# A change to a kernel

A Trainium2 kernel in Tile. Each change is traced through the code before it is run; then its result is given, and at the end why.

## The inputs

From the reference program:

~~~python
D_MODEL = 1024
BATCH = 1
SEQ = 2048
DEPTH = 1
DEC_BATCH = 8
DEC_SEQ = 1
PAST_LEN = 4096
PAGE_SIZE = 128
HEAD_DIM = 64
N_HEADS = D_MODEL // HEAD_DIM
KV_HEADS = N_HEADS // 4
GROUP = N_HEADS // KV_HEADS
Q_W = N_HEADS * HEAD_DIM
KV_W = KV_HEADS * HEAD_DIM
WINDOW = 128
BLK = WINDOW
N_BUCKETS = 32
MAX_EXACT = N_BUCKETS // 2
MAX_DIST = WINDOW
ATT_SCALE = HEAD_DIM ** -0.5
RNN_W = D_MODEL
N_BLOCKS = 16
BLOCK_W = RNN_W // N_BLOCKS
CONV_W = 4
LRU_C = 8.0
EPS = 1e-6
NEG = -1e30
SPLITS = (Q_W, KV_W, KV_W, Q_W, RNN_W, RNN_W, D_MODEL, D_MODEL)
IN_W = sum(SPLITS)
kernel_name = 'hybrid_swa_sink_rglru_gated_merge_step'
_drawn_inputs = setup_inputs
def setup_inputs(seed: int = 0) -> dict:
    key = jax.random.key(seed)
    ks = jax.random.split(key, 28)
    f32 = jnp.float32
    nrm = lambda k, s, sc: jax.random.normal(k, s, f32) * sc
    W = min(WINDOW, PAST_LEN)
    a8 = jax.random.uniform(ks[22], (DEPTH, RNN_W), f32, minval=0.9, maxval=0.999)
    s = a8 ** (1.0 / LRU_C)
    lam = jnp.log(s) - jnp.log1p(-s)
    return {
        'x_prompt': nrm(ks[0], (BATCH, SEQ, D_MODEL), 1.0),
        'x_sample': nrm(ks[1], (DEC_BATCH, DEC_SEQ, D_MODEL), 1.0),
        'cache_k': nrm(ks[2], (DEPTH, DEC_BATCH, W, KV_HEADS, HEAD_DIM), 1.0),
        'cache_v': nrm(ks[3], (DEPTH, DEC_BATCH, W, KV_HEADS, HEAD_DIM), 1.0),
        'state_conv': nrm(ks[4], (DEPTH, DEC_BATCH, CONV_W - 1, RNN_W), 1.0),
        'state_h': nrm(ks[5], (DEPTH, DEC_BATCH, RNN_W), 0.5),
        'c_prompt': nrm(ks[6], (BATCH, D_MODEL), 1.0),
        'c_sample': nrm(ks[7], (DEC_BATCH, D_MODEL), 1.0),
        'rel_table': nrm(ks[8], (N_BUCKETS, N_HEADS), 0.5),
        'norm_g': 1.0 + nrm(ks[9], (DEPTH, D_MODEL), 0.02),
        'w_ada': nrm(ks[10], (DEPTH, D_MODEL, 3 * D_MODEL), 0.5 * D_MODEL ** -0.5),
        'b_ada': nrm(ks[11], (DEPTH, 3 * D_MODEL), 0.01),
        'w_in': nrm(ks[12], (DEPTH, D_MODEL, IN_W), D_MODEL ** -0.5),
        'q_norm_g': 1.0 + nrm(ks[13], (DEPTH, HEAD_DIM), 0.02),
        'k_norm_g': 1.0 + nrm(ks[14], (DEPTH, HEAD_DIM), 0.02),
        'sinks': nrm(ks[15], (DEPTH, N_HEADS), 0.5),
        'w_conv': nrm(ks[16], (DEPTH, CONV_W, RNN_W), CONV_W ** -0.5),
        'b_conv': nrm(ks[17], (DEPTH, RNN_W), 0.01),
        'w_rg_a': nrm(ks[18], (DEPTH, N_BLOCKS, BLOCK_W, BLOCK_W), BLOCK_W ** -0.5),
        'b_rg_a': nrm(ks[19], (DEPTH, RNN_W), 0.01),
        'w_rg_x': nrm(ks[20], (DEPTH, N_BLOCKS, BLOCK_W, BLOCK_W), BLOCK_W ** -0.5),
        'b_rg_x': nrm(ks[21], (DEPTH, RNN_W), 0.01),
        'lru_lambda': lam,
        'w_proj_attn': nrm(ks[23], (DEPTH, Q_W, D_MODEL), Q_W ** -0.5),
        'w_proj_rnn': nrm(ks[24], (DEPTH, RNN_W, D_MODEL), RNN_W ** -0.5),
        'w_out': nrm(ks[25], (DEPTH, D_MODEL, D_MODEL), D_MODEL ** -0.5),
    }
def setup_inputs(seed=0):
    import zlib
    import numpy as np
    out = dict(_drawn_inputs(seed))
    spreads = {}
    factors = {'rel_table': 4.781,
     'norm_g': 3.062,
     'b_ada': 2.823,
     'q_norm_g': 8.0,
     'k_norm_g': 2.911,
     'sinks': 64.0,
     'b_rg_a': 43.23,
     'b_rg_x': 28.704,
     'b_conv': 4.168}
    for name, (base, spread) in spreads.items():
        noise = np.random.default_rng([zlib.crc32(name.encode()), seed]).standard_normal(out[name].shape)
        drawn = base * np.exp(spread * noise) if base else spread * noise
        out[name] = __import__('jax').numpy.asarray(drawn.astype(out[name].dtype))
    for name, factor in factors.items():
        out[name] = (out[name] * factor).astype(out[name].dtype)
    return out
~~~

## The kernel

This version passes the check below. Parts that the changes do not touch are left out, as marked.

~~~python
import heapq
import math
from contextlib import ExitStack
import numpy as np
import concourse.bass as bass
import concourse.tile as tile
from concourse import mybir
from concourse.masks import make_identity
from concourse._compat import with_exitstack
F32 = mybir.dt.float32
F32R = mybir.dt.float32r
I32 = mybir.dt.int32
# ... lines 13 to 33 left out
def tile_hybrid_step(ctx: ExitStack, tc: tile.TileContext, x_prompt, x_sample, cache_k, cache_v, state_conv,
# ... lines 35 to 66 left out
    class Ring:
        def __init__(self, pool, tag, n):
            self.pool, self.tag, self.idle, self.held = pool, tag, list(range(n)), {}
        def get(self, shape, dt=F32):
            i = self.idle.pop(0)
# ... lines 72 to 76 left out
    def free(*ts):
        for t in ts:
            r = rings[id(t) in rings[1].held]
            r.idle.append(r.held.pop(id(t))[1])
# ... lines 81 to 329 left out
    def phase_h(line, t0):
        def group(g, t0):
# ... lines 332 to 343 left out
            for i in range(4):
                line.on(t0 + 2 * i, LOAD, lambda i=i: load(i))
                line.on(t0 + 4 + 2 * i, CHAIN, lambda i=i: rms_rows([xts[i][:, h * 512:(h + 1) * 512] for h in range(2)], P))
            for f in range(KT):
                line.on(t0 + 11 + f, SIDE, lambda f=f: turn(f))
        for g in range(2):
            group(g, t0 + 12 * g)
# ... lines 351 to 406 left out
    def phase_kv(s, hT, sa, kT, vt, wk, wv, start, tts, side, attn):
# ... lines 408 to 417 left out
        def evac(ps, tt):
            pend.append(k_tile(s, tt, ps, kT))
            next(pend[-1])
            v_tile(s, tt, ps[:, 256:512], vt)
        def flush(n):
            while len(pend) > n:
                next(pend.pop(0))
        next(attn)
        for tt, ps in start:
            evac(ps, tt)
        for tt in tts[:-2]:
# ... lines 429 to 433 left out
            next(side, None)
            next(side, None)
# ... lines 436 to 438 left out
        for tt, ps in two:
            half(ps, tt, 0)
            flush(0)
            next(side, None)
        drop(wk[0:4] + wv[0:4])
        next(attn)
# ... lines 445 to 451 left out
    def phase_attn(s, hT, sa, kT, vt, chunks, line):
# ... lines 453 to 596 left out
        N = len(seq)
# ... lines 598 to 608 left out
        def ga_half(n):
# ... lines 610 to 635 left out
            if c == len(chunks) - 1:
                drop(wga.pop(f))
# ... lines 638 to 640 left out
        want = [4, 6] + [2 * nt] * (N - 2)
        order = [((0, 0, 2 * N - 1)[n], 0, 2, "g", f, 0, h) for n, f in enumerate(GA) for h in range(2)]
# ... lines 643 to 648 left out
        def prefetch(most=2):
            while loads and len(raws) < most:
                kind, n, r = loads.pop(0)
                raws.append(q_raw(n, r) if kind == "q" else ga_raw(n))
        def weights(i, end):
            while order and order[0][:2] <= (i, end):
                kind, n, _, h = order.pop(0)[3:]
                dst = (wqs if kind == "q" else wga).setdefault(n, [])
                dst.extend(split_raw(raws[0], 256 if kind == "q" else 128, halves=(h,)))
                if h == 1:
                    if s == 1 and kind == "g":
                        raw = [r_.rearrange("p (k c) -> p k c", c=128) for r_ in raws[0]]
                        gsm.append(samples_gemm([raw[k // 4][:, k % 4, :] for k in range(KT)], P, hsF,
                                                (sgaS if n < KT else maS)[:, n % KT:n % KT + 1, :], PG,
                                                PT))
                        next(gsm[-1])
                    raws.pop(0)
                    prefetch()
        hdone, gsm = 0, []
# ... lines 668 to 676 left out
        pinned[0] = True
        weights(-1, 1)
        ps_, ss_, qn_, qk_, c_, sm_, lt_ = {}, {}, {}, {}, {}, {}, {}
        for i in range(N + 2):
            gsm_ready = len(gsm)
            def fill(n):
                nonlocal hdone
                while hdone < n:
                    evac = ga_half(hdone)
                    if evac:
                        evac()
                    hdone += 1
            def slot(n):
                if N - 3 <= i <= N:
                    line.emit(4 * (i - N - 1) + n)
            if 2 <= i:
                lt_[i - 2] = [stage_b4(*x) for x in sm_.pop(i - 2)]
            if 1 <= i <= N:
                ub, tb = seq[i - 1]
                if tb == 0 and ub % 2 == 0:
                    mbs[ub // 2] = S([8, P])
                    ld.dma_start(mbs[ub // 2], Md[:, ub // 2 * 8:ub // 2 * 8 + 8])
            slot(0)
            if i < N:
                u, tp = seq[i]
                ps_[i] = PG()
                gemm_a(ps_[i], wqs[u], hT, 2 * tp * P, 0)
            elif i == N:
                fill(nh - 3)
            else:
                line.emit(0)
            if 1 <= i <= N:
                qk_[i - 1] = stage_b1(ub, tb, qn_.pop(i - 1))
            weights(2 * i + 1, 1)
            slot(1)
            if i < N:
                if s == 1 and tp == 1:
                    next(smp[u])
                if pend:
                    next(pend.pop(0))
                gemm_a(ps_[i], wqs[u], hT, (2 * tp + 1) * P, 1)
                if pend:
                    next(pend.pop(0))
                if tp == 3:
                    drop(wqs.pop(u))
                if s == 1 and tp == 1:
                    next(smp[u])
                sq = stage_a1(ps_[i])
            elif i == N:
                fill(nh - 2)
            else:
                line.emit(1)
            if 2 <= i:
                t2 = seq[i - 2][1]
                c_[i - 2] = [stage_c1(2 * t2 + t, lt) for t, lt in enumerate(lt_.pop(i - 2))]
            if 1 <= i <= N:
                lts = [stage_b0(ub) for _ in range(2)]
            if 2 <= i:
                c_[i - 2] = [fn() for fn in c_[i - 2]]
            if i < N:
                ss_[i] = stage_a3(sq)
                if s == 1 and tp == 2:
                    next(smp[u])
            if i == N + 1:
                line.emit(2)
            if 1 <= i <= N:
                lps = stage_b2(ub, tb, *qk_.pop(i - 1))
            if 2 <= i:
                u2, t2 = seq[i - 2]
                po = stage_c2(u2, c_.pop(i - 2))
                if u2 == 3:
                    free(vt[1][t2])
            slot(2)
            if 1 <= i <= N:
                sm_[i - 1] = [stage_b3(ub, 2 * tb, lps[0], lts[0])]
            if i < N:
                qn_[i] = stage_a2(ps_.pop(i), ss_.pop(i))
            if 2 <= i and u2 > 0:
                stage_c3(u2, t2, po)
            if 1 <= i <= N:
# ... lines 757 to 762 stand in the diff
            if 2 <= i and t2 == 3:
                for f in (2 * u2, 2 * u2 + 1):
                    st.dma_start(yad[s, f], ya[f])
# ... lines 766 to 774 stand in the diff
            free(sa)
        free(*vt[0])
        yield
    def sample_attn():
        def window(cache, i, c):
            bb, Gp = c // 2, c % 2
            t = Tt([4, P])
            for r0, r1 in ((0, 112), (112, 127)):
                ld.dma_start(t[r0:r1].rearrange("p b (g d) -> p b g d", g=2),
                             cache[0, 4 * bb:4 * bb + 4, r0 + 1:r1 + 1, 2 * Gp:2 * Gp + 2, :]
                             .rearrange("b t g d -> t b g d"))
            ld.dma_start(t[127:128], knd[4 * bb:4 * bb + 4, i, Gp * P:(Gp + 1) * P].unsqueeze(0))
            return t
        kw = [window(cache_k, 0, 0)]
        bs = H([2, P])
        G_.memset(bs, 0.0)
        sks = M([2])
        G_.memset(sks, 0.0)
        for b4 in range(4):
            r = slice(b4 * 32, b4 * 32 + 8)
            ld.dma_start(bs[r], Ed[:, 0:P].rearrange("(G r) w -> r G w", G=2))
            ld.dma_start(sks[r], sinks[0].rearrange("(G r) -> r G", G=2))
        yield
        yield
        yield
        lp = PT().rearrange("p (c k) -> p c k", c=4)
        for c in range(4):
            bb, Gp = c // 2, c % 2
            if c < 3:
                kw.append(window(cache_k, 0, c + 1))
            ps = PT()
            for b in range(4):
                T_.transpose(ps[:, b * P:(b + 1) * P], kw[c][:, b, :], ident)
            free(kw[c])
            kt = Tt([4, P])
            V.tensor_copy(kt, ps.rearrange("p (b k) -> p b k", b=4))
            qd = H([4, 32])
            G_.memset(qd, 0.0)
            for gg in range(2):
                r = slice(gg * 64, gg * 64 + 64)
                V.tensor_copy(qd[r, :, gg * 4:gg * 4 + 4],
                              qsT[r, Gp * 4:Gp * 4 + 4, 4 * bb:4 * bb + 4].rearrange("p j b -> p b j"))
            yield
            for b in range(4):
                T_.matmul(lp[32 * b:32 * b + 32, c, :], qd[:, b, :], kt[:, b, :], start=True, stop=True)
            free(kt)
            yield
        G_.tensor_scalar(sks, sks, -1.0, None, op0=ALU.mult)
        lt = Tt([4, 129])
        nmx, sm = M([4]), M([4])
        for c in range(4):
            V.tensor_copy(lt[:, c, 128:129], sks[:, c % 2:c % 2 + 1])
            V.tensor_tensor_reduce(lt[:, c, 0:P], lp[:, c, :], bs[:, c % 2, :], scale=1.0,
                                   scalar=sks[:, c % 2:c % 2 + 1], op0=ALU.add, op1=ALU.min,
                                   accum_out=nmx[:, c:c + 1])
        for c in range(4):
            A.activation(lt[:, c, :], lt[:, c, :], AF.Exp, bias=nmx[:, c:c + 1], scale=-1.0, accum_out=sm[:, c:c + 1])
        yield
        V.reciprocal(sm, sm)
        V.tensor_tensor(lt[:, :, 0:P], lt[:, :, 0:P], sm.unsqueeze(2).broadcast_to([P, 4, P]), op=ALU.mult)
        vw = [window(cache_v, 1, 0)]
        yield
        yield
        ps = PT()
        for c in range(4):
            T_.transpose(ps[:, c * P:(c + 1) * P], lt[:, c, 0:P], ident)
        free(lt)
        pT = Tt([4, P])
        V.tensor_copy(pT, ps.rearrange("p (c r) -> p c r", c=4))
        yield
        po = PT()
        for c in range(4):
            if c < 3:
                vw.append(window(cache_v, 1, c + 1))
            for b in range(4):
                T_.matmul(po[32 * b:32 * b + 32, c * P:(c + 1) * P], pT[:, c, 32 * b:32 * b + 32], vw[c][:, b, :],
                          start=True, stop=True)
            free(vw[c])
            yield
        free(pT)
        on = Tt([4, P])
# ... lines 856 to 873 left out
    EVAC, SIDE, SPLIT, FORM, CHAIN, LATE, STORE, LOAD = range(8)
    class Line:
        def __init__(self):
            self.mm, self.ev, self.now, self.cnt = [], {}, -99, 0
        def on(self, t, rank, fn):
            self.cnt += 1
            heapq.heappush(self.ev.setdefault(max(t, self.now), []), (rank, self.cnt, fn))
# ... lines 881 to 897 left out
        def steps(self, gen, ts, rank):
            for t in ts:
                self.on(t, rank, lambda: next(gen, None))
    def samples_at(line, t, q, n, xF, dst, done=None):
# ... lines 902 to 910 left out
        def copy():
            mn = H([256])
            A.copy(mn[:, :n], box.pop()[:, :n])
            box.append(mn)
        def back():
            mn = box.pop()
# ... lines 917 to 920 left out
        def reduce():
            ps = box.pop()
# ... lines 923 to 934 left out
    class Fast:
        def __init__(self, line, F, src, evac, samples=None, base=None, late=False):
# ... lines 937 to 947 left out
        def mm(self, n):
# ... lines 949 to 958 left out
            free(*self.W.pop(wn))
            if self.final:
                free(*self.F[xn])
        def place(self, s):
# ... lines 963 to 1001 left out
            def add(i, j, bn):
                x, t = part.pop((i, j))
# ... lines 1004 to 1015 left out
            line.on(s[3] + 1, EVAC, lambda: keep(1, 1, "Y"))
            line.on(s[4] + 1, EVAC, lambda: add(1, 1, "X"))
            line.on(s[5] + 1, EVAC, lambda: add(0, 1, "Y"))
            line.on(s[6] + 1, EVAC, last)
    class Plain:
        ORDER = ((0, 0), (0, 1), (1, 0), (1, 1))
        def __init__(self, line, x, load, evac, samples=None, order=ORDER):
            self.line, self.x, self.load, self.evac, self.samples, self.order = line, x, load, evac, samples, order
            self.q, self.W, self.bank, self.gone, self.early = {}, {}, {}, {}, 0
        def mm(self, n):
            h, c = self.order[n]
            if h == 0:
                self.bank[c] = PG()
            ps = self.bank[c]
            for k in range(4):
                wh, wl = (t[:, k, :] for t in self.W[h])
                xh, xl = (self.x[4 * h + k][c][:, i, :] for i in range(2))
                T_.matmul(ps, wh, xh, start=(h == 0 and k == 0), stop=False)
                T_.matmul(ps, wh, xl, start=False, stop=False)
                T_.matmul(ps, wl, xh, start=False, stop=(h == 1 and k == 3))
            if h not in [o[0] for o in self.order[n + 1:]]:
                free(*self.W.pop(h))
            if (h, c) in self.gone:
                free(*(self.x[4 * h + k][c] for k in range(4)))
        def place(self, s):
            line, q = self.line, self.q
            def load(h):
                q[h] = Tt([4, P])
                self.load(q[h], h)
            def split(h):
                self.W[h] = Tt([4, P], F32R), Tt([4, P], F32R)
                split_to(*self.W[h], q[h])
                free(q[h])
            for h in range(2):
                n = min(n for n in range(4) if self.order[n][0] == h)
                line.on(s[n] - self.early - LOADS, LOAD, lambda h=h: load(h))
                line.on(s[n] - self.early - AHEAD, SPLIT, lambda h=h: split(h))
            if self.samples:
                xF, dst, done = self.samples
                samples_at(line, s[0] - self.early - AHEAD, lambda k, i: q[k // 4][:, k % 4, :], P, xF, dst, done)
            for n, (h, c) in enumerate(self.order):
                if h == 1:
                    line.on(s[n] + 1, EVAC, lambda c=c: self.evac(c, self.bank.pop(c)))
    def stages(s, hT, hT1=None, side=None):
        line = Line()
        seq = []
        def sample(*a):
            return a if s == 1 else None
        def chunk(d, f, j):
            return d[s, f, :, j * 512:(j + 1) * 512]
        def in_cols(c0):
            return lambda t, i, j: ld.dma_start(t, w_in[0][j * 512:(j + 1) * 512, c0 + i * P:c0 + (i + 1) * P]
                                                .rearrange("(k p) c -> p k c", p=P))
        F = {n: [hT[k0 + k][c] for k in range(4)] for n, k0, c in (("x11", 0, 0), ("x21", 4, 0), ("x22", 4, 1))}
        F.update({n: [None] * 4 for n in ("T1", "T2", "T3", "T4")})
        def forms_of_h(k, t0):
            x = {}
            def load():
                for n, f, c in (("x11", k, 0), ("x12", k, 1), ("x22", k + 4, 1), ("x21", k + 4, 0)):
                    x[n] = Tt([512])
                    ld.dma_start(x[n], chunk(hd, f, c))
            def sub(e, a, b, o):
                e.tensor_tensor(x[o], x[a], x[b], op=ALU.subtract)
            def split(n, src):
                F[n][k] = S([2, 512], F32R)
                split_to(F[n][k][:, 0, :], F[n][k][:, 1, :], x[src])
            def before():
                sub(V, "x12", "x11", "x11")
                x["T2"] = Tt([512])
                sub(V, "x22", "x11", "T2")
            def first():
                split("T2", "T2")
                sub(G_, "x22", "x12", "x12")
                sub(G_, "x21", "T2", "x21")
                free(x["x22"], x["T2"])
            def second():
                split("T1", "x11")
                split("T3", "x12")
                free(x["x11"], x["x12"])
            def third():
# ... lines 1096 to 1102 stand in the diff
        def store_tanh(dst, f, j, x, t):
            if t is None:
                t = Tt([512])
                A.activation(t, x, AF.Tanh, scale=0.5)
                x = t
            else:
                line.after(0, LATE, lambda: A.activation(x, x, AF.Tanh, scale=0.5))
            def store():
                st.dma_start(chunk(dst, f, j), x)
                free(t)
            line.after(1, STORE, store)
        def tanh_S(d):
            return lambda: A.activation(d, d, AF.Tanh, scale=0.5)
        def merge(off, p, dst, dstS):
            d = dstS[:, 2 * p:2 * p + 2, :]
            return Fast(line, F, in_cols(off + 256 * p), lambda i, j, x, t: store_tanh(dst, 2 * p + i, j, x, t),
                        sample(hsF, d, tanh_S(d)))
        def load_cols(w, c0):
            def load(t, h):
                ld.dma_start(t, w[h * 512:(h + 1) * 512, c0:c0 + P].rearrange("(k p) c -> p k c", p=P))
            return load
        m1 = Plain(line, hT, load_cols(w_in[0], OFF_MA + P), lambda c, ps: store_tanh(tmad, 1, c, ps, None),
                   sample(hsF, maS[:, 1:2, :], tanh_S(maS[:, 0:2, :])))
        m1.gone, m1.early = {(0, 1)}, 2
        mr0 = merge(OFF_MR, 0, tmd, mrS)
        mr0.early = 3
        def attn_gate(p):
            def load(t, i, j):
                f = 2 * p + i
                for gg in range(2):
                    c = OFF_GA + gg * 256 + f // 4 * 512 + f % 4 * 64
                    ld.dma_start(t[:, :, gg * 64:gg * 64 + 64], w_in[0][j * 512:(j + 1) * 512, c:c + 64]
                                 .rearrange("(k p) c -> p k c", p=P))
            def evac(i, j, x, t):
                y = chunk(yad, 2 * p + i, j)
                th, yt = Tt([512]), Tt([512])
                ld.dma_start(yt, y)
                def tanh():
                    A.activation(th, x, AF.Tanh, scale=0.5)
                def silu():
                    V.scalar_tensor_tensor(th, th, 1.0, x, op0=ALU.add, op1=ALU.mult)
                    if t is not None:
                        free(t)
                def mult():
                    V.tensor_tensor(th, th, yt, op=ALU.mult)
                    free(yt)
                def store():
                    st.dma_start(y, th)
                    free(th)
                if t is None:
                    tanh()
                    line.after(0, LATE, silu)
                else:
                    line.after(0, LATE, tanh)
                    line.after(1, EVAC, silu)
                line.after(1, CHAIN, mult)
                line.after(2, STORE, store)
            return Fast(line, F, load, evac, sample(hsF, sgaS[:, 2 * p:2 * p + 2, :], None))
        ga1 = attn_gate(1)
        seq += [(m1, 0), (m1, 1), (mr0, 0), (m1, 2), (m1, 3), (ga1, 0), (mr0, 1), (ga1, 1)]
# ... lines 1163 to 1169 stand in the diff
                seq.extend([(a, n), (b, n)])
            return t0
        def rnn(p):
            fs = (2 * p, 2 * p + 1)
            fsl = slice(2 * p, 2 * p + 2)
            xr, wg, gt, smp = {}, {}, {}, {}
            def xr_evac(i, j, x, t):
                f = fs[i]
                if t is None:
                    t = Tt([516])
                    A.copy(t[:, 3:515], x)
                xr[i, j] = t
                if j == 0:
                    line.after(0, CHAIN, lambda: V.tensor_copy(t[:, 0:3], XC[:, f, :]))
                if (i, 1 - j) in xr:
                    a, b = xr[i, 0], xr[i, 1]
                    line.after(0, CHAIN, lambda: V.tensor_copy(b[:, 0:3], a[:, 512:515]))
                    line.after(0, CHAIN, lambda: V.tensor_copy(XC[:, f, :], b[:, 512:515]))
            def gr_evac(i, j, x, t):
                th = Tt([512])
                def first():
                    A.activation(th, x, AF.Tanh, scale=0.5)
                def second():
                    V.scalar_tensor_tensor(th, th, 1.0, x, op0=ALU.add, op1=ALU.mult)
                    if t is not None:
                        free(t)
                def store():
                    st.dma_start(chunk(sgd, fs[i], j), th)
                    free(th)
                if t is None:
                    first()
                    line.after(0, LATE, second)
                else:
                    line.after(0, LATE, first)
                    line.after(1, EVAC, second)
                line.after(2, STORE, store)
            def gate_weights(i):
                for g, w in enumerate((w_rg_a, w_rg_x)):
                    for b in range(2):
                        ld.dma_start(wgr[i][b * 64:b * 64 + 64, g, b * 64:b * 64 + 64], w[0, 2 * fs[i] + b])
            def gate_split(i):
                wg[i] = H([2, P], F32R), H([2, P], F32R)
                split_to(*wg[i], wgr[i])
            def chain(i, j, c):
                f = fs[i]
                v = gt[i, j] = {}
                def conv():
                    x = xr[i, j]
                    t = v["x"] = Tt([512])
                    A.activation(t, x[:, 0:512], AF.Identity, scale=VT[:, 32 + f:33 + f], bias=VT[:, 64 + f:65 + f])
                    for k in range(1, 4):
                        V.scalar_tensor_tensor(t, x[:, k:k + 512], VT[:, 32 + 8 * k + f:33 + 8 * k + f], t,
                                               op0=ALU.mult, op1=ALU.add)
                    free(x)
                def split():
                    v["h"], v["l"] = Tt([512], F32R), Tt([512], F32R)
                    split_to(v["h"], v["l"], v["x"])
                def gates():
                    wgh, wgl = wg[i]
                    for g in range(2):
                        ps = v[g] = PT()
                        T_.matmul(ps, wgh[:, g, :], v["h"], start=True, stop=False)
                        T_.matmul(ps, wgh[:, g, :], v["l"], start=False, stop=False)
                        T_.matmul(ps, wgl[:, g, :], v["h"], start=False, stop=True)
                    free(v["h"], v["l"])
                def tanhs():
                    for g, n in enumerate("ri"):
                        v[n] = Tt([512])
                        A.activation(v[n], v[g], AF.Tanh, scale=0.5, bias=ba2[:, 8 * g + f:8 * g + f + 1])
                def exps():
                    v["a"] = Tt([512])
                    A.activation(v["a"], v["r"], AF.Exp, scale=c4[:, 8 + f:9 + f], bias=c4[:, 8 + f:9 + f])
                    A.activation(v["r"], v["r"], AF.Tanh, scale=c4[:, f:f + 1], bias=c4[:, f:f + 1])
                    V.scalar_tensor_tensor(v["i"], v["i"], 1.0, v["x"], op0=ALU.add, op1=ALU.mult)
                    free(v["x"])
                def square():
                    v["s"] = Tt([512])
                    A.activation(v["s"], v["a"], AF.Square)
                def under():
                    V.scalar_tensor_tensor(v["r"], v["s"], 1.0, v["r"], op0=ALU.add, op1=ALU.mult)
# ... lines 1250 to 1324 left out
            t0 = pair(ux, ug)
            c = {(0, 0): t0 + 12, (0, 1): t0 + 15, (1, 0): t0 + 22, (1, 1): t0 + 25}
# ... lines 1327 to 1346 left out
        def load_split(src, x, k, c, t, ahead):
# ... lines 1348 to 1356 left out
            line.on(t, FORM, split)
# ... lines 1358 to 1369 left out
        def pa(f):
# ... lines 1371 to 1383 left out
            t0 = len(seq)
            seq.extend((u, n) for n in range(4))
            for c in range(2):
                line.on(t0 + c, LOAD, lambda c=c: load(c))
# ... lines 1388 to 1394 left out
        def pr(f):
# ... lines 1396 to 1406 left out
            def store(c):
                t1 = ts.pop(c)[0]
# ... lines 1409 to 1416 left out
            t0 = len(seq)
            if f < KT - 2:
                seq.extend((u, n) for n in range(4))
            for c in range(2):
                line.on(t0 + (c - 1 if f < KT - 2 else 4 * c + f - KT), LOAD, lambda c=c: load(c))
# ... lines 1422 to 1434 left out
        def forms_of_out(k, t0):
# ... lines 1436 to 1462 left out
            for t, fn in ((0, load), (5, scale), (7, first), (8, second), (9, third)):
                line.on(t0 + t, LOAD if fn is load else FORM, fn)
            for name, src, t in (("T1", "x11", -7), ("T3", "x12", -5), ("x22", "x22", -3), ("T4", "x21", 2)):
                line.on(pr_end + t + k // 2, FORM, lambda name=name, src=src: (split(name, src), free(x[src])))
# ... lines 1467 to 1469 left out
        def out(u):
# ... lines 1471 to 1485 left out
            return Fast(line, O, src, evac, base=lambda i, j: x.pop((i, j)), late=u < 2), load
        for u in range(0, 4, 2):
            (a, la), (b, lb) = out(u), out(u + 1)
            t0 = pair(a, b)
            for n, i, j in ((0, 0, 0), (2, 0, 1), (3, 1, 1), (6, 1, 0)):
                for t, fn in ((t0 + 2 * n, la), (t0 + 2 * n + 1, lb)):
# ... lines 1492 to 1494 left out
        def samples_out(u):
            q = {}
            t0 = pr_end + 1 + 5 * u
# ... lines 1498 to 1503 left out
            line.on(t0 - 4, LOAD, load)
            samples_at(line, t0, lambda k, i: q[k // 2][:, k % 2, i * P:(i + 1) * P], 256, mgF, z,
                       lambda: V.tensor_tensor(o, z, g[:, :, 0:NS], op=ALU.mult))
            line.on(t0, LATE, lambda: free(*q.values()))
# ... lines 1508 to 1541 left out
    def reload_h(line, hT, k, c, t):
# ... lines 1543 to 1551 left out
        line.on(t, FORM, split)
# ... lines 1553 to 1704 left out
    for f in range(KT + 2):
# ... lines 1706 to 1729 left out
        if f == 4:
            next(rest)
        if f in (5, 6):
            next(table)
# ... lines 1734 to 1738 left out
    next(rest)
# ... lines 1740 to 1782 left out
    line = stages(0, hT, hT1, side)
# ... lines 1784 to 1787 left out
    line = stages(1, hT1)
# ... lines 1789 to 1816 left out
~~~

## The check

Each version is built for the chip and then run in the instruction-level simulator with its race detector on. The run must end, and the outputs must be finite and agree with the reference within bounds. A version can fail by a data race, a semaphore race, a deadlock, NaN or inf, wrong values, a read of memory that it has not written, or a refusal by the build. The simulator fills memory that was never written with NaN and refuses most reads of bytes that still belong to an earlier tile. Tile gives a tile its slot at its first write; tiles of one tag take their slots in the order in which the code first writes them, while other ready work may be reordered; a deadlock over slots is found when the kernel is built.

## Change 1, to the kernel above

~~~diff
--- before.py
+++ after.py
@@ -757,6 +757,10 @@
                 sm_[i - 1].append(stage_b3(ub, 2 * tb + 1, lps[1], lts[1]))
                 if ub % 2 and tb == 3:
                     free(mbs.pop(ub // 2), *kT[ub // 2])
+            if i == N:
+                if gsm:
+                    next(gsm.pop(0))
+                slot(3)
             fill(want[i] if i < N else nh)
             if 2 <= i and u2 == 0:
                 stage_c3(u2, t2, po)
@@ -766,9 +770,10 @@
                     free(ya.pop(f))
             if s == 1 and i < N and tp > 1:
                 next(smp[u])
-            if gsm and gsm_ready:
+            if gsm and gsm_ready and i != N:
                 next(gsm.pop(0))
-            slot(3)
+            if i != N:
+                slot(3)
         for g in gsm:
             next(g)
         if sa is not None:
@@ -1096,7 +1101,7 @@
                 split("T4", "x21")
                 free(x["x21"])
             line.on(t0 - 4, LOAD, load)
-            line.on(t0 - 1, FORM, before)
+            line.on(max(t0 - 1, -1), FORM, before)
             line.on(t0, FORM, first)
             line.on(t0 + 1, FORM, second)
             line.on(max(t0 + 2, 3), FORM, third)
@@ -1163,7 +1168,7 @@
         for n in range(2, 7):
             seq += [(mr0, n), (ga1, n)]
         for k in range(4):
-            forms_of_h(k, (0, 2, 4, 6)[k])
+            forms_of_h(k, (-1, 1, 3, 5)[k])
         def pair(a, b):
             t0 = len(seq)
             for n in range(7):
~~~

### Trace

1. The diff, hunk by hunk.
 - Hunk 1 (after line 756): at `i == N`, `next(gsm.pop(0))` and `slot(3)` are placed before `fill(want[i] if i < N else nh)`. It touches sample PSUM tiles from `PG`/`PT`, `sgaS`/`maS`, and every line event at time -1.
 - Hunk 2 (line 766 on): the old two calls are kept for `i != N` only.
 - Hunk 3 (line 1099): `before` goes from `t0 - 1` to `max(t0 - 1, -1)`.
 - Hunk 4 (line 1166): `forms_of_h` start times go from 0, 2, 4, 6 to -1, 1, 3, 5. It touches `Tt` and `S` ring slots, `hd` reads and `F["T1".."T4"]`.

2. Is any slot emitted twice or skipped? `slot(n)` runs `line.emit(4 * (i - N - 1) + n)` for `N - 3 <= i <= N`. At `i = N-3` it emits -16..-13, at `N-1` -8..-5, at `N` -4..-1. At `i = N` the new block emits -1 once, and the old site is guarded by `i != N`. At `i = N+1` the code calls `emit(0)`, `emit(1)`, `emit(2)`, and the guarded `slot(3)` would emit nothing, because its own test fails. The sequence -16..2 remains whole and ascending, which closes the question.

3. Can the `gsm` pop at `i = N` meet a generator that was not ready? The new test drops `gsm_ready`. The printed `order` gives gate weights keys (0,0), (0,0) and (2N-1,0). The first two are taken by `i = 0`, and `weights(2 * i + 1, 1)` takes the third at `i = N-1`, since (2N-1,0) <= (2N-1,1). The first two are popped well before `i = N`. At `N-1` the third is appended with `gsm_ready` 0, and at `N` it is popped in both versions. The printed order therefore gives one pop at `N` either way. Lines 643 to 648 are left out; the printed call to `next(gsm[-1])` primes each generator at creation, so even a fresh one would only be advanced to its second stage.

4. Does the earlier `-1` emission run ahead of `maS` being written? `tanh_S(maS[:, 0:2, :])` is the `done` of the `m1` sample and needs the column that the last `gsm` stage may write. The new block runs `next(gsm.pop(0))` first and `slot(3)` second, which is the old relative order. Closed by the order of those two lines.

5. Event times of the forms, new against old.
 - k=0: load -5 (was -4), before -1 (was -1), first -1 (was 0), second 0 (was 1), third 3 (was 3).
 - k=1: load -3, before 0, first 1, second 2, third 3 (was 4).
 - k=2: load -1, before 2, first 3, second 4, third 5.
 - k=3: load 1, before 4, first 5, second 6, third 7.

6. Without the `max`, `before` for k=0 would land at -2; with it, `before` and `first` share -1. Could `first` go first? Both are pushed with rank `FORM`, and the heap key is `(rank, self.cnt, fn)`. `before` is registered earlier and has the smaller count, so it pops first. `before` makes `x11 = x12 - x11` and `T2 = x22 - x11`; `first` then splits `T2`, overwrites `x12`, makes `x21 = T2 - x21` and frees `x22` and `T2`. Those are the same values as before. `second` at 0 and `third` at 3 still follow.

7. Does any load come after its use? `LOAD` is the last rank, yet each load is at least three steps ahead: -5 to -1, -3 to 0, -1 to 2, 1 to 4. Time -5 belongs to `i = N-1`, inside the emission window. Reads of `hd` move by one slot only, and the framework orders tile accesses. The pieces `x` are separate dictionaries per `k`, so three events sharing time 3 do not mix.

8. Does `third` for k=1 at 3 harm anything? It needs `x21` from `first` at 1, which is done, and writes `F["T4"][1]`, whose consumer `mr0` starts at its own unchanged position. Earlier production satisfies every reader.

9. Ring `S`: does the earlier split run out of slots? `Ring.get` does `self.idle.pop(0)`, so an empty ring stops the build. Cumulative `S` needs, old: 1 at t=0, 3 at 1, 4 at 2, 7 at 3. New: 1 at -1, 3 at 0, 4 at 1, 6 at 2, 9 at 3. `m1.gone = {(0, 1)}` returns four `hT` pieces with matmul 1 at t=1, so the new demand for three at t=0 precedes that return. Before it, at `i = N`, `free(mbs.pop(ub // 2), *kT[ub // 2])` stands ahead of the new `slot(3)`, and the earlier `kT[0]` was freed the same way at `ub = 1`. `mbs` is one `S` slot; the ring of `kT` and the ring sizes are left out. By t=3 the loop is over and `free(sa)` and `free(*vt[0])` have run, which is where `max(t0 + 2, 3)` keeps the `T4` splits.

10. Ring `Tt`: at -1 the old code held 5 form tiles for k=0 and 4 for k=1, nine in all. The new code allocates `T2`, frees it and `x22`, then loads k=2 at the lowest rank: 3 + 4 + 4 = 11. The old code reached the same 11 at t=0. The new 11 come before `fill(nh)`, whose last half executes `drop(wga.pop(f))`, so three more form tiles stand beside the gate weights and whatever the gate evacuation takes. The ring size is unseen, so no shortage can be shown; the growth is small.

11. PSUM: can `fill(nh)` now deadlock between two sample stages? The fill runs the last two gate halves, and it now sits after -1 and before 0 instead of after -2 and before -1. A sample bank written at -1 and copied at 0 would be held across those two halves. It would block only if the pool had no free slot for the tiles of those two halves. Yet `Plain` alone keeps `bank[0]` and `bank[1]` open while `mr0` takes its own bank at t=2, so the pool is deeper than two if, as printed for `Plain`, these share `PG`. The Trainium skill's PSUM page warns that engines on one bank and quadrant collide; here each live tile has its own bank and the framework adds the waits.

12. Operand legality: the moved `sub(G_, ...)` calls read and write `Tt` tiles in SBUF, so the skill's ban on GpSimd in PSUM is not touched. No new operand or name appears.

13. Weighing: event order, values, sample order and emission are all intact. The riskiest new access is the `S`/`Tt` allocation one step earlier, ahead of `fill(nh)` and, at t=0, ahead of the `hT` return. The frees of `mbs` and `kT` printed just above the new block supply slots, and no printed line shows a shortage. The forecast is a pass, with a slot shortage at build as the remaining danger.

Verdict before the run: it passes the check (chance of passing: 74 in 100).

### Result

The version passed the check. It also gave the right result on a Trainium2 chip.

## Why change 1 passed

A near version read memory that it had not written, or went out of bounds:

~~~text
RuntimeError: Attempt to read data for sbuf tensor maS_25_135 (id: 29) accessed memory that's partially uninitialized
~~~

From that version to this one:

~~~diff
--- before.py
+++ after.py
@@ -759,4 +759,6 @@
                     free(mbs.pop(ub // 2), *kT[ub // 2])
             if i == N:
+                if gsm:
+                    next(gsm.pop(0))
                 slot(3)
             fill(want[i] if i < N else nh)
@@ -769,5 +771,5 @@
             if s == 1 and i < N and tp > 1:
                 next(smp[u])
-            if gsm and gsm_ready:
+            if gsm and gsm_ready and i != N:
                 next(gsm.pop(0))
             if i != N:
~~~

The weakest spot is the one sample result still outstanding at `i == N`. By the printed `order`, the last gate weight has key `(2 * N - 1, 0)`, so `weights` primes its generator at `i = N - 1`. `gsm_ready` was taken as 0 there, so the generator is advanced only at `i = N`. Its destination is `maS[:, n % KT:n % KT + 1, :]` when `n >= KT`.

`m1` supplies `maS[:, 1:2, :]` itself, but its `tanh_S(maS[:, 0:2, :])` reads both columns. In this version `next(gsm.pop(0))` stands directly above `slot(3)`, so the remaining column is written in code before the line emits time -1.

The near version had `slot(3)` moved ahead of `fill` and left the pop below it. Its run stopped on `maS_25_135` being "partially uninitialized". That fits one column written and one not. The reader is likely that tanh, since the message names the tensor but no instruction. Those two hunks are the only difference between the failing and the passing version.

The rule comes from the code and the check: the write must precede its reader in the order in which the code issues them, because an unwritten read creates no dependency on a later write. `i != N` at the old site rules out a second pop there; by the printed `order` the one generator is gone by then, so `if gsm` would stop it as well.

The trace in hindsight. Step 4 decided it: it named `tanh_S(maS[:, 0:2, :])`, the column from `gsm`, and the order of the two lines. Step 3 supported it by counting the one pop left at `N`. Step 6 has one value wrong: `sub(G_, "x21", "T2", "x21")` makes `x21 = x21 - T2`, not `T2 - x21`; the change does not touch that line, so the step's conclusion that the values are unchanged stands. The last step ranked the `S`/`Tt` allocation as the riskiest access, while the near run shows the `maS` read to be the place that broke.

The pass settles the doubts left open in steps 9, 10 and 11: ring sizes and bank depth suffice for this build. Those steps rested on unprinted ring sizes and on the `PG` pool. Step 4 also took the time of `done` from unprinted lines.

To carry over. When a call that emits queued work is moved earlier in a loop trip, list the buffers its events read and check that each pending generator that fills them is advanced above the new position, on that same trip.
